# A change to a kernel

A Trainium2 kernel in Tile. Each change is traced through the code before it is run; then its result is given, and at the end why.

## The inputs

From the reference program:

~~~python
D_MODEL = 1024
BATCH = 1
SEQ = 1024
DEPTH = 1
DSA_PATTERNS = ((128, 1), (512, 4), (2048, 16))
DSA_GROUPS = 3
DSA_HEADS = 8
DSA_HEAD_DIM = 64
DSA_WIDTH = DSA_HEADS * DSA_HEAD_DIM
DSA_BLOCK = 128
ROPE_THETA = 10000.0
GDN_HEADS = 8
GDN_KEY_DIM = 64
GDN_VAL_DIM = 64
GDN_K_WIDTH = GDN_HEADS * GDN_KEY_DIM
GDN_V_WIDTH = GDN_HEADS * GDN_VAL_DIM
GDN_CONV = 4
GDN_CHUNK = 64
NORM_EPS = 1e-6
IN_SIZES = (
    DSA_GROUPS * 3 * DSA_WIDTH,
    DSA_WIDTH,
    2 * GDN_K_WIDTH + GDN_V_WIDTH,
    GDN_V_WIDTH,
    GDN_HEADS,
    GDN_HEADS,
    D_MODEL,
    D_MODEL,
)
IN_WIDTH = sum(IN_SIZES)
kernel_name = 'hybrid_dilated_attn_gated_deltanet_block'
_drawn_inputs = setup_inputs
def setup_inputs(seed: int = 0) -> dict:
    key = jax.random.key(seed)
    ks = jax.random.split(key, 12)
    f32 = jnp.float32
    x = jax.random.normal(ks[0], (BATCH, SEQ, D_MODEL), f32)
    norm_w = 1.0 + 0.05 * jax.random.normal(ks[1], (DEPTH, D_MODEL), f32)
    w_in = jax.random.normal(ks[2], (DEPTH, D_MODEL, IN_WIDTH), f32) * D_MODEL ** -0.5
    conv_w = jax.random.normal(ks[3], (DEPTH, GDN_CONV, 2 * GDN_K_WIDTH + GDN_V_WIDTH), f32) * GDN_CONV ** -0.5
    a_log = jnp.log(jax.random.uniform(ks[4], (DEPTH, GDN_HEADS), f32, 1.0, 16.0))
    dt_bias = 0.5 * jax.random.normal(ks[5], (DEPTH, GDN_HEADS), f32)
    gdn_norm_w = 1.0 + 0.05 * jax.random.normal(ks[6], (DEPTH, GDN_VAL_DIM), f32)
    w_up_a = jax.random.normal(ks[7], (DEPTH, DSA_WIDTH, D_MODEL), f32) * DSA_WIDTH ** -0.5
    w_up_b = jax.random.normal(ks[8], (DEPTH, GDN_V_WIDTH, D_MODEL), f32) * GDN_V_WIDTH ** -0.5
    w_out = jax.random.normal(ks[9], (DEPTH, D_MODEL, D_MODEL), f32) * D_MODEL ** -0.5
    final_norm_w = 1.0 + 0.05 * jax.random.normal(ks[10], (D_MODEL,), f32)
    return {'x': x, 'norm_w': norm_w, 'w_in': w_in, 'conv_w': conv_w, 'a_log': a_log,
            'dt_bias': dt_bias, 'gdn_norm_w': gdn_norm_w, 'w_up_a': w_up_a, 'w_up_b': w_up_b,
            'w_out': w_out, 'final_norm_w': final_norm_w}
def setup_inputs(seed=0):
    import zlib
    import numpy as np
    out = dict(_drawn_inputs(seed))
    spreads = {}
    factors = {'gdn_norm_w': 3.654}
    for name, (base, spread) in spreads.items():
        noise = np.random.default_rng([zlib.crc32(name.encode()), seed]).standard_normal(out[name].shape)
        drawn = base * np.exp(spread * noise) if base else spread * noise
        out[name] = jnp.asarray(drawn.astype(out[name].dtype))
    for name, factor in factors.items():
        out[name] = (out[name] * factor).astype(out[name].dtype)
    return out
~~~

## The kernel

This version passes the check below. Parts that the changes do not touch are left out, as marked.

~~~python
from contextlib import ExitStack
import numpy as np
import concourse.bass as bass
import concourse.tile as tile
from concourse import mybir
from concourse._compat import with_exitstack
F32 = mybir.dt.float32
F16 = mybir.dt.float16
BF16 = mybir.dt.bfloat16
AF = mybir.ActivationFunctionType
ALU = mybir.AluOpType
AX = mybir.AxisListType
PSUM = bass.MemoryType.PSUM
S = 1024
# ... lines 15 to 43 left out
def hybrid_block(ctx: ExitStack, tc: tile.TileContext, A):
    nc = tc.nc
    V, SC, PE, GP = nc.vector, nc.scalar, nc.tensor, nc.gpsimd
    def STT(out, in0, scalar, in1, op0, op1, eng=None):
        (eng or V).scalar_tensor_tensor(out, in0, scalar, in1, op0=op0, op1=op1)
    def TT(out, in0, in1, op, eng=None):
        (eng or V).tensor_tensor(out, in0, in1, op)
# ... lines 51 to 53 left out
    def bank(tag, bufs):
        return ps.tile([128, 512], F32, name=f"ps_{tag}", tag=tag, bufs=bufs)
    start = [ctx.enter_context(ExitStack()) for _ in range(2)]
    wst = ctx.enter_context(tc.tile_pool(name="wst", bufs=1))
    sp = start[0].enter_context(tc.tile_pool(name="start", bufs=1))
# ... lines 59 to 77 left out
    ident = part(128)
    normw = part(KT)
    later = part(128)
    upto = part(128)
# ... lines 82 to 88 left out
    gnw = part(1)
# ... lines 90 to 99 left out
    V.tensor_scalar(nw16, normw, H_SCALE, None, op0=ALU.mult)
    first = base.tile([128, 1], F32, name="first")
    SC.activation(first, epsc, AF.Sqrt)
    def load_w(src, c, n=256, eng=None):
# ... lines 104 to 112 left out
    def mm3_steps(out, w, mov, ks=range(KT), first=True, last=True):
# ... lines 114 to 116 left out
        for i, k in enumerate(ks):
            PE.matmul(out, lhsT=wh(k), rhs=mh(k), start=first and i == 0, stop=False, skip_group_check=True)
            PE.matmul(out, lhsT=wh(k), rhs=ml(k), start=False, stop=False, skip_group_check=True)
            PE.matmul(out, lhsT=wl(k), rhs=mh(k), start=False, stop=last and i == len(ks) - 1,
                      skip_group_check=True)
# ... lines 122 to 125 left out
    def proj(w, ct, hf, out):
        hi, lo = w
        p = bank("mm", 3)
        cs, ts = slice(ct * 128, ct * 128 + 128), slice(hf * 512, hf * 512 + 512)
# ... lines 130 to 136 left out
    class Feed:
# ... lines 138 to 140 left out
        def add(self, name, src, gen):
            self.units.append((name, src, gen))
        def later(self, n, fn):
# ... lines 144 to 147 left out
        def fetch(self, src, tiles, at):
            for c in range(2):
                with tc.high_priority():
                    st = load_w(src, c)
                if at:
                    self.later(at[c], lambda st=st, c=c: self.split(st, *tiles, c))
                else:
                    self.split(st, *tiles, c)
        def prefetch(self, i, at):
            if i < len(self.units) and i not in self.w:
                self.w[i] = unit_tiles()
                self.fetch(self.units[i][1], self.w[i], at)
        def step(self):
# ... lines 161 to 169 left out
            if self.left == 0:
                assert next(self.cur, "end") == "end"
                self.done.add(self.units[len(self.done)][0])
# ... lines 173 to 192 left out
    def add_squares(i, acc, c):
        eng = GP
        for k in (4 * c, 4 * c + 2):
            dst = acc if k == 0 else sp.tile([128, 2, 256], F32, name="sq", tag="sq", bufs=2)
            SC.activation(dst, xs[i][:, k:k + 2], AF.Square)
            if k:
                TT(acc, acc, dst, ALU.add, eng)
        if c:
            TT(acc[:, 0], acc[:, 0], acc[:, 1], ALU.add, eng)
    def new_acc(i):
        return xt[:, i, 0:512].rearrange("p (a b) -> p a b", a=2)
    def rstd(i, acc):
        pr = bank("G", 2)
        for tt in range(2):
            PE.matmul(pr[:, tt:tt + 1], lhsT=acc[:, 0, tt * 128:tt * 128 + 128], rhs=ones[:, 0:1],
                      start=(tt == 0), stop=True, skip_group_check=True)
        r = rr[:, 2 * i:2 * i + 2]
        SC.activation(r, pr[:, 0:2], AF.Sqrt, bias=epsc, scale=1.0 / D)
        V.reciprocal(r, r)
        TT(diag, ident[:, None, :].to_broadcast([128, 2, 128]), r[:, :, None].to_broadcast([128, 2, 128]), ALU.mult)
    def spread(i):
        pb = bank("G", 2)
        PE.matmul(pb[:, :256], lhsT=ones, rhs=diag.rearrange("p a b -> p (a b)"), start=True, stop=True)
        return pb
    def scale_x(i, pb, c, eng=None):
        for k in range(4 * c, 4 * c + 4):
            x = xs[i][:, k]
            STT(x, x, nw16[:, k:k + 1], pb[:, :256], ALU.mult, ALU.mult, eng)
    def split_h(i, c, n=4):
        for k in range(4 * c, 4 * c + 4, n):
            x, hl = xs[i][:, k:k + n], [h[:, k:k + n, i * 256:i * 256 + 256] for h in (h_hi, h_lo)]
            SC.copy(hl[0], x)
            TT(hl[1], x, hl[0], ALU.subtract)
    def quarter(p, w, ct, i):
        cs, ts = slice(ct * 128, ct * 128 + 128), slice(i * 256, i * 256 + 256)
        mm3(p[:, i % 2 * 256:i % 2 * 256 + 256], (lambda k: w[0][:, k, cs], lambda k: w[1][:, k, cs]),
            (lambda k: h_hi[:, k, ts], lambda k: h_lo[:, k, ts]), first=(i % 2 == 0))
    def rstd_rows(t):
        for c in range(2):
            junk = sp.tile([128, 2, 256], F32, name="sq", tag="sq", bufs=2).rearrange("p a b -> p (a b)")
            SC.activation(junk, xt[:, t, 512 * c:512 * c + 512], AF.Square, accum_out=ss[:, 2 * t + c:2 * t + c + 1])
        s0, s1 = ss[:, 2 * t:2 * t + 1], ss[:, 2 * t + 1:2 * t + 2]
        SC.activation(s0, s0, AF.Identity, bias=epsc, scale=1.0 / D)
        SC.activation(s1, s1, AF.Sqrt, bias=s0, scale=1.0 / D)
        V.reciprocal(s1, s1)
    def scale_rows(t):
        for c in range(2):
            x, n = xt[:, t, 512 * c:512 * c + 512], nwr[:, 512 * c:512 * c + 512]
            STT(x, x, ss[:, 2 * t + 1:2 * t + 2], n, ALU.mult, ALU.mult)
    def turn_rows(t):
        pts = [bank("G", 2), bank("G", 2)]
        for k in range(KT):
            PE.transpose(pts[k // 4][:, k % 4 * 128:k % 4 * 128 + 128], xt[:, t, 128 * k:128 * k + 128], ident)
        return pts
    def split_rows(t, pts, cs=(0, 1)):
        for c in cs:
# ... lines 249 to 251 left out
            STT(lo, p, H_SCALE, hi, ALU.mult, ALU.subtract)
    def rows_product(ps_, w, t, c):
        ts = slice(t * 128, t * 128 + 128)
        for a, b in ((0, h_hi), (0, h_lo), (1, h_hi)):
            for ct in range(2):
                for k in range(4 * c, 4 * c + 4):
                    PE.matmul(ps_[ct][:, ts], lhsT=w[a][:, k, ct * 128:ct * 128 + 128], rhs=b[:, k, ts],
                              start=(a == 0 and b is h_hi and t == 0 and k == 0), stop=(a == 1 and k == KT - 1),
                              skip_group_check=True)
    src = [A["w"][att_unit(2, 0, i)] for i in range(2)]
    w_first = [unit_tiles(), unit_tiles()]
    stage = [load_w(src[0], c, eng=nc.sync) for c in range(2)]
# ... lines 264 to 267 left out
    stage += [load_w(src[1], c, eng=nc.sync) for c in range(2)]
# ... lines 269 to 272 left out
    qk = [[bank("mm", 3), bank("mm", 3)], [bank("S", 2), bank("S", 2)]]
    ss = base.tile([128, 8], F32, name="ss0")
    with tc.manual_schedule(engines={nc.vector.engine, nc.scalar.engine}):
# ... lines 276 to 280 left out
        V.tensor_scalar(wq[0][:, 0:4], stage[0], W_SCALE, None, op0=ALU.mult)
# ... lines 282 to 333 left out
        V.tensor_copy(hide_b, hide64)
        V.tensor_copy(ident_b, ident)
        V.tensor_scalar(cw, convw, 0.5 * P_SCALE, None, op0=ALU.mult)
        q = [bank("mm", 3), bank("O", 1)]
        for ct in range(2):
            quarter(q[ct], wq, ct, 2)
# ... lines 340 to 343 left out
    def new_oT(br, ct, pool):
        n = 2 if ct < 2 else 3
        oT[br, ct] = pool.tile([128, S], F32, name=f"oT{br}{ct}", tag=f"oT{br}{n}", bufs=n)
    dram = {}
    for g in (1, 2):
        for hs in range(2):
            dram[g, hs] = tc.dram_tile([S, 264], F32, name=f"og{g}{hs}")
    kp_ = ctx.enter_context(ExitStack())
    kp = kp_.enter_context(tc.tile_pool(name="keys", bufs=1, side="right"))
    kT = [kp.tile([128, 16, 64], F32, name=f"kT{c}") for c in range(4)]
# ... lines 354 to 357 left out
    tabs = rp.tile([128, 2, S], F32, name="tabs")
# ... lines 359 to 362 left out
    def rope_evict(p, ct, offset=None):
        with tc.high_priority(offset=offset):
            x = rp.tile([128, 512], F32, name="rx", tag=f"rx{ct}", bufs=2)
            SC.copy(x, p)
        return x
    def rope_half(g, pt, hf, ab, offset=0):
        d = DIL[g]
        ts = slice(hf * 512, hf * 512 + 512)
        with tc.high_priority(offset=offset):
            cos, sin = tabs[:, 0, ts], tabs[:, 1, ts]
            for n, (u, v, op) in (("A", (0, 1, ALU.subtract)), ("B", (1, 0, ALU.add))):
# ... lines 374 to 379 left out
                ov = o.rearrange("p (n r) -> p r n", r=d)
                nn = 512 // d
                dst = [pt[n + x].rearrange("p (r n) -> p r n", r=d)[:, :, hf * nn:hf * nn + nn]
                       for x in "hl"]
                SC.copy(dst[0], ov)
                TT(dst[1], ov, dst[0], ALU.subtract)
    def rope_out(pt, pieces):
        with tc.high_priority():
            for name, dst in pieces:
                for hd in range(4):
                    for o in dst(hd):
                        nc.sync.dma_start(out=o, in_=pt[name][32 * hd:32 * hd + 32])
    def rope_tiles():
        return {n: rp.tile([128, S], F16, name=f"pc{n}", tag=f"pc{n}", bufs=1) for n in ("Ah", "Al", "Bh", "Bl")}
    def rope_unit(g, tiles, what):
        def gen(w):
            pt = rope_tiles()
            pieces = pieces_of(tiles(), what)
            for hf in range(2):
                ab = []
                def out(p):
                    ab.append(rope_evict(p, len(ab)))
                    if len(ab) == 2:
                        rope_half(g, pt, hf, ab)
                        if hf == 1:
                            rope_out(pt, pieces)
                for ct in range(2):
                    yield from proj(w, ct, hf, out)
        return gen
    def rope_first(g, ws, pieces):
        pts = [rope_tiles(), {}]
        for n in "AB":
            both = ap.tile([128, 2, S], F16, name=f"pk{n}", tag="Vh" if n == "A" else "Vl", bufs=2)
            pts[1][n + "h"], pts[1][n + "l"] = both[:, 0], both[:, 1]
        for pt, banks in zip(pts, qk):
            rope_half(g, pt, 0, [rope_evict(p, ct, 0) for ct, p in enumerate(banks)], 0)
        ab = [q, [bank("S", 2), bank("S", 2)]]
        for i, u in ((2, 1), (3, 0), (3, 1)):
            for ct in range(2):
                quarter(ab[u][ct], ws[u], ct, i)
        for pt, banks in zip(pts, ab):
            rope_half(g, pt, 1, [rope_evict(p, ct) for ct, p in enumerate(banks)])
        for pt, pc in zip(pts, pieces):
            rope_out(pt, pc)
    def qk_tiles():
        return (ap.tile([128, 4, S], F16, name="Qs", tag="Qs", bufs=2),
                ap.tile([128, 4, S], F16, name="Ks", tag="Ks", bufs=2),
                ap.tile([128, 4, S], F16, name="Kl", tag="Kl", bufs=2))
# ... lines 428 to 445 left out
    def v_unit(g, tiles):
        def gen(w):
# ... lines 448 to 451 left out
            for jj in range(4):
                p = bank("mm", 3)
                for u in range(2):
                    j = 2 * jj + u
                    for i, _ in enumerate(mm3_steps(
                            p[:, u * 256:u * 256 + 256], (lambda k: tok(g, h_hi, k, j), lambda k: tok(g, h_lo, k, j)),
                            (lambda k: wh[:, k], lambda k: wl[:, k]), first=(u == 0))):
                        if u == 1 and i == KT - 1:
                            with tc.high_priority():
# ... lines 461 to 463 left out
                                STT(vl, p, H_SCALE * P_SCALE, vh, ALU.mult, ALU.subtract)
# ... lines 465 to 468 left out
    def att_run(g, hs, ts, pace):
        Q, K, Kl, Vh, Vl = ts
# ... lines 471 to 477 left out
        def scores(s):
# ... lines 479 to 485 left out
            psc = bank("S", 2)
            ks = slice(kb[0] * 128, kb[0] * 128 + 128 * nk)
            qs = slice(j * 128, j * 128 + 128)
            for u in range(2):
                hd = 2 * u + par
                out = psc[:, u * 256:u * 256 + 128 * nk]
                PE.matmul(out, lhsT=Q[:, hd, qs], rhs=K[:, hd, ks], start=(u == 0), stop=False,
                          skip_group_check=True)
                PE.matmul(out, lhsT=Q[:, hd, qs], rhs=Kl[:, hd, ks], start=False, stop=True,
                          skip_group_check=True)
            P = ap.tile([128, 2, 256], F32, name="sm", tag="sm", bufs=2)
            Ps[s] = P
            for u in range(2):
                hd = 2 * u + par
                with tc.high_priority():
                    V.tensor_tensor_reduce(P[:, u, :128 * nk], psc[:, u * 256:u * 256 + 128 * nk], mask,
                                           -cexp, -NEG, ALU.add, ALU.min, accum_out=osb[:, 256 + hd:257 + hd])
# ... lines 503 to 506 left out
        def turn(s):
            nk = len(blocks(steps[s][0]))
            P = Ps.pop(s)
            pt = bank("G", 2)
            for u in range(2):
                for i in range(nk):
                    c = (u * nk + i) * 128
                    PE.transpose(pt[:, c:c + 128], P[:, u, i * 128:i * 128 + 128], ident)
            n = 256 * nk
            th = ap.tile([128, 512], F16, name="th", tag="th", bufs=2)
            tl = ap.tile([128, 512], F16, name="tl", tag="tl", bufs=2)
            with tc.high_priority():
                SC.copy(th[:, :n], pt[:, :n])
                TT(tl[:, :n], pt[:, :n], th[:, :n], ALU.subtract)
            ths[s] = th, tl
        def values(s):
# ... lines 523 to 525 left out
            th, tl = ths.pop(s)
            if par == 0:
                pos[j] = bank("O", 1)
            po = pos[j]
            for u in range(2):
                hd = 2 * u + par
                out = po[:, hd * 64:hd * 64 + 64]
                vs = slice(hd * 64, hd * 64 + 64)
                for i, b in enumerate(kb):
                    c = slice((u * nk + i) * 128, (u * nk + i) * 128 + 128)
                    PE.matmul(out, lhsT=th[:, c], rhs=Vh[:, b, vs], start=(hd == 0 and i == 0), stop=False,
                              skip_group_check=True)
                    PE.matmul(out, lhsT=th[:, c], rhs=Vl[:, b, vs], start=False, stop=False,
                              skip_group_check=True)
                    PE.matmul(out, lhsT=tl[:, c], rhs=Vh[:, b, vs], start=False, stop=(i == nk - 1),
                              skip_group_check=True)
# ... lines 542 to 544 left out
            SC.copy(osb[:, :256], po[:, :256])
            if g == 1:
                dst = dram[g, hs].rearrange("(n r) c -> r n c", r=4)[j // 2, 128 * (j % 2):128 * (j % 2) + 128]
                nc.scalar.dma_start(out=dst, in_=osb)
# ... lines 549 to 567 left out
    def combine(hs, j, osb):
        rows = slice(j * 128, j * 128 + 128)
        og = ap.tile([128, 2, 264], F32, name="og", tag="og", bufs=2)
        for i, g in enumerate((1, 2)):
            nc.sync.dma_start(out=og[:, i], in_=dram[g, hs][rows])
        md = ap.tile([128, 3, 8], F32, name="md", tag="md", bufs=2)
        V.tensor_copy(md[:, 0], osb[:, 256:264])
        V.tensor_copy(md[:, 1:3], og[:, :, 256:264])
# ... lines 576 to 580 left out
        TT(sml, md[:, :, :4], mx[:, 0:1].to_broadcast([128, 3, 4]), ALU.subtract)
        SC.activation(f, sml, AF.Exp, scale=-1.0)
        TT(sml, f, md[:, :, 4:8], ALU.mult)
        TT(mx[:, 1], sml[:, 0], sml[:, 1], ALU.add)
        TT(mx[:, 1], mx[:, 1], sml[:, 2], ALU.add)
        V.reciprocal(mx[:, 2], mx[:, 1])
        STT(f, f, 1.0 / H_SCALE, mx[:, 2:3].to_broadcast([128, 3, 4]), ALU.mult, ALU.mult)
        def hv(x):
            return x.rearrange("p (h v) -> p h v", v=64)
        for i, src in ((1, og[:, 0, :256]), (2, og[:, 1, :256]), (0, osb[:, :256])):
            TT(hv(src), hv(src), f[:, i, :, None].to_broadcast([128, 4, 64]), ALU.mult)
        acc = ap.tile([128, 256], F32, name="acc", tag="acc", bufs=2)
        TT(acc, og[:, 0, :256], og[:, 1, :256], ALU.add)
        TT(acc, acc, osb[:, :256], ALU.add)
        def turn_out():
            pt = bank("G", 2)
            for c in range(2):
                PE.transpose(pt[:, c * 128:c * 128 + 128], acc[:, c * 128:c * 128 + 128], ident)
            for c in range(2):
                SC.copy(oT["a", 2 * hs + c][:, rows], pt[:, c * 128:c * 128 + 128])
# ... lines 601 to 605 left out
    STT(wbas[:, :, 16:32], wba, W_SCALE, wbas[:, :, 0:16], ALU.mult, ALU.subtract)
# ... lines 607 to 609 left out
    def gate_unit(i, out):
        br, u = ("a", i) if i < 4 else ("b", i - 4)
        def gen(w):
            for c in range(2):
                for hf in range(2):
                    def take(p):
                        with tc.high_priority():
                            out(br, 2 * u + c, hf, p)
                    yield from proj(w, c, hf, take)
        feed.add(("gate", i), A["w"][U_GATE + i], gen)
    def gate_spill(br, dt, hf, p):
        if hf == 0:
            gsp[br, dt] = tc.dram_tile([128, S], F32, name=f"gsp{br}{dt}")
        t = gpool[0].tile([128, 512], F32, name="gst", tag=gpool[1], bufs=2)
        SC.activation(t, p, AF.Tanh, scale=0.5 * P_SCALE)
        nc.sync.dma_start(out=gsp[br, dt][:, hf * 512:hf * 512 + 512], in_=t)
    def gate_keep(pool, tag, bufs):
        def f(br, dt, hf, p):
            if hf == 0:
                sig[br, dt] = pool().tile([128, S], F32, name=f"sg{br}{dt}", tag=tag, bufs=bufs)
            SC.activation(sig[br, dt][:, hf * 512:hf * 512 + 512], p, AF.Tanh, scale=0.5 * P_SCALE)
        return f
    sets = [(g, hs) for g in (2, 1, 0) for hs in range(2)]
    tiles = {}
# ... lines 634 to 639 left out
    for s in sets:
        src = [A["w"][att_unit(*s, i)] for i in range(3)]
        if s != sets[0]:
            feed.add(("q",) + s, src[0], rope_unit(s[0], tiles_of(s), 0))
            feed.add(("k",) + s, src[1], rope_unit(s[0], tiles_of(s), 1))
        feed.add(("v",) + s, src[2], v_unit(s[0], tiles_of(s)))
# ... lines 646 to 661 left out
    pctx = ctx.enter_context(ExitStack())
    pp_ = pctx.enter_context(tc.tile_pool(name="gpre", bufs=1))
    gpool[:] = pp_, "gst"
    def conv_unit(hb, what, dst_of, then=None):
        def gen(w):
            for c in range(2):
                cidx = 4 * what + 2 * hb + c
                dst = dst_of(c)
                last = []
                for hf in range(2):
                    def take(p):
                        with tc.high_priority():
                            xc = pp_.tile([128, 515], F32, name="xc", tag="xc", bufs=2)
                            if hf == 0:
                                V.memset(xc[:, 0:3], 0.0)
                            else:
                                V.tensor_copy(xc[:, 0:3], last[0][:, 512:515])
                            SC.copy(xc[:, 3:515], p)
                            a = pp_.tile([128, 512], F32, name="ca", tag="ca", bufs=2)
                            SC.activation(a, p, AF.Copy, scale=cw[:, cidx, 3:4])
                            for j in (2, 1, 0):
# ... lines 683 to 695 stand in the diff
        conv_unit(hb, 1, lambda c, hb=hb: kT[2 * hb + c])
    ba = pp_.tile([128, 8, 16], F32, name="ba")
    pba = bank("mm", 3)
    for t in range(8):
        tk = slice(t * 128, t * 128 + 128)
        for k in range(KT):
            PE.matmul(pba[:, t * 32:t * 32 + 32], lhsT=h_hi[:, k, tk], rhs=wbas[:, k], start=(t == 0 and k == 0),
                      stop=False, skip_group_check=True)
            PE.matmul(pba[:, t * 32:t * 32 + 16], lhsT=h_lo[:, k, tk], rhs=wbas[:, k, 0:16], start=False,
                      stop=(k == KT - 1), skip_group_check=True)
        feed.tick(1)
# ... lines 707 to 714 stand in the diff
    V.reciprocal(beta, beta)
    TT(gg, ba[:, :, 8:16], dtb[:, None, :].to_broadcast([128, 8, 8]), ALU.add)
    STT(tmpa, gg, -1.0, gg, ALU.mult, ALU.max)
    SC.activation(tmpa, tmpa, AF.Exp, scale=-1.0)
    SC.activation(tmpa, tmpa, AF.Ln, bias=onec)
    STT(gg, gg, 0.0, tmpa, ALU.max, ALU.add)
    ea = pp_.tile([128, 8], F32, name="ea")
# ... lines 722 to 734 stand in the diff
    ones64 = pp_.tile([128, 64], F32, name="ones64")
    V.memset(ones64, 1.0)
# ... lines 737 to 744 stand in the diff
    feed.run(att_run(*sets[-1], tiles[sets[-1]], ATT_PACE_LAST))
    att.close()
    gctx = ctx.enter_context(ExitStack())
    gp = gctx.enter_context(tc.tile_pool(name="gdn", bufs=1, side="right"))
    p2_ = pctx.enter_context(tc.tile_pool(name="gpre2", bufs=1))
    def bc(x, n):
        return x[..., None].to_broadcast(list(x.shape) + [n])
# ... lines 752 to 758 stand in the diff
    rk = gp.tile([128, 8, 8], F32, name="rk")
# ... lines 760 to 765 stand in the diff
        if post != 1.0:
            V.tensor_scalar(dst, dst, post, None, op0=ALU.mult)
    def heads_h2(x):
        return x.rearrange("p t (q e) -> p t e q", e=2)
    def decay(hb):
        gh = heads_h2(gg[:, :, 4 * hb:4 * hb + 4])
        for t in range(8):
            gm = p2_.tile([128, 2, 2, 64], F32, name="gm", tag="gm", bufs=2)
            TT(gm, bc(gh[:, t], 64), upto64[:, None, None, :].to_broadcast([128, 2, 2, 64]), ALU.mult)
            if t == 0:
                feed.tick(2)
            p = bank("G", 2)
            PE.matmul(p[:, :256], lhsT=later, rhs=gm.rearrange("p a b c -> p (a b c)"), start=True, stop=False)
            PE.matmul(p[:, :256], lhsT=ident_b, rhs=hide_b[:, None, :].to_broadcast([128, 4, 64]),
                      start=False, stop=True)
            SC.activation(E[hb][:, t].rearrange("p a b c -> p (a b c)"), p[:, :256], AF.Exp)
            feed.tick(2)
    kd_d = tc.dram_tile([8, 128, 8, 64], F32, name="kd_d")
    kds = []
    def spill_keys(hb, t0, p):
        hs = slice(4 * hb, 4 * hb + 4)
# ... lines 787 to 789 left out
        with tc.high_priority():
            TT(kd, p.rearrange("p (t h c) -> p t h c", t=2, c=64), bc(eGl[:, t0:t0 + 2, hs], 64), ALU.mult)
        nc.sync.dma_start(out=kd_d[t0:t0 + 2, :, hs].rearrange("t p h c -> p t h c"), in_=kd)
    def sumsq(hb, src, dst, take=None):
        for t0 in range(0, 8, 2):
            p = bank("S", 2)
            for t in (0, 1):
                for c in range(2):
                    o = (2 * t + c) * 128
                    PE.transpose(p[:, o:o + 128],
                                 src[2 * hb + c][:, 2 * (t0 + t):2 * (t0 + t) + 2].rearrange("p c i -> p (c i)"), ident)
            if take:
                take(hb, t0, p)
            with tc.high_priority():
                SC.activation(p, p, AF.Square)
                V.tensor_reduce(dst[:, t0:t0 + 2], p.rearrange("p (t h c) -> p t h c", t=2, c=64), AX.X, ALU.add)
            feed.tick(2)
    def pairs(hb, src, dst):
        for t0 in (0, 4):
            for h2 in range(2):
                p = bank("G", 2)
                rows = slice(64 * h2, 64 * h2 + 64)
                for tt in range(4):
                    for c in range(2):
                        for c2 in range(2):
                            ch = 2 * (t0 + tt) + c2
                            o = (tt * 2 + c) * 64
                            PE.matmul(p[64 * c2:64 * c2 + 64, o:o + 64], lhsT=kT[2 * hb + c][rows, ch],
                                      rhs=src[2 * hb + c][rows, ch], start=(tt == 0 and c == 0), stop=True,
                                      skip_group_check=True)
                fl = lambda x: x[:, t0:t0 + 4, h2].rearrange("p t q i -> p t (q i)")
                with tc.high_priority():
                    TT(fl(dst), p.rearrange("p (t m) -> p t m", t=4), fl(E[hb]), ALU.mult)
                feed.tick(2)
    def keys_side(hb):
        hsl = slice(4 * hb, 4 * hb + 4)
        sumsq(hb, kT, kss, spill_keys)
# ... lines 827 to 832 stand in the diff
        pairs(hb, kT, MT[hb])
        m_d = tc.dram_tile([4, 32, 32, 32], F32, name=f"m_d{hb}")
        for kb in range(4):
            b = kb % 2
            nc.sync.dma_start(out=m_d[kb].rearrange("n j i -> j n i"),
                              in_=MT[hb][32 * kb:32 * kb + 32].rearrange("p t e q i -> p (t e q) i")[:, :, 32 * b:32 * b + 32])
        feed.tick(4)
        pp = bank("G", 2)
        PE.transpose(pp[0:64, 0:128], pack.rearrange("p a t h -> p (a t h)"), ident)
        packT = p2_.tile([64, 128], F32, name="packT", tag="packT", bufs=1)
        SC.copy(packT, pp[0:64, 0:128])
        sc_d = tc.dram_tile([2, 4, 32, 32], F32, name=f"sc_d{hb}")
        for i in range(2):
            nc.sync.dma_start(out=sc_d[i].rearrange("k n i -> n k i"),
                              in_=packT[32 * i:32 * i + 32].rearrange("p (k i) -> p k i", i=32))
        bsc = p2_.tile([128, 2, 32], F32, name="bsc", tag="bsc", bufs=2)
        nc.sync.dma_start(out=bsc, in_=sc_d.rearrange("a k n i -> (k n) a i"))
        return m_d, bsc
    def solve(hb, m_d, bsc):
        As = p2_.tile([128, 32, 32], F32, name="As", tag="As", bufs=1)
        nc.sync.dma_start(out=As.rearrange("p j i -> p (j i)"), in_=m_d.rearrange("k n j i -> (k n) (j i)"))
# ... lines 854 to 856 left out
        GP.memset(X, 0.0)
        GP.memset(X.rearrange("p a b -> p (a b)")[:, ::33], 1.0)
        for k in range(31):
            n = 31 - k
            tmp = p2_.tile([128, 256], F32, name="stmp", tag="stmp", bufs=1)
            tv = tmp[:, :(k + 1) * n].rearrange("p (a b) -> p a b", b=n)
            TT(tv, As[:, k:k + 1, k + 1:].to_broadcast([128, k + 1, n]),
               X[:, :k + 1, k:k + 1].to_broadcast([128, k + 1, n]), ALU.mult)
            TT(X[:, :k + 1, k + 1:], X[:, :k + 1, k + 1:], tv, ALU.subtract)
        T1 = p2_.tile([128, 32, 32], F32, name="T1", tag="As", bufs=1)
        STT(T1, X.rearrange("p j i -> p i j"), -1.0, bsc[:, 1, :, None].to_broadcast([128, 32, 32]),
# ... lines 868 to 873 left out
    def merge(hb, u_d, t_d):
        U = MT[hb]
        T1p = p2_.tile([128, 8, 4, 32], F32, name="T1p", tag="T1p", bufs=1)
        for kb in range(4):
# ... lines 878 to 881 left out
            nc.sync.dma_start(out=U[32 * kb:32 * kb + 32].rearrange("p t e q i -> p (t e q) i")[:, :, 32 * b:32 * b + 32],
                              in_=u_d[kb].rearrange("n j i -> j n i"))
        def left(t):
            py = bank("S", 2)
            for h in range(4):
                for c2 in range(2):
                    r = 64 * c2
                    PE.matmul(py[r + 32:r + 64, h * 32:h * 32 + 32],
                              lhsT=U[r:r + 32, t, h // 2, h % 2, 32:64], rhs=T1p[r:r + 32, t, h],
                              start=(h == 0), stop=True, skip_group_check=True)
            Y = p2_.tile([128, 4, 32], F32, name="Y", tag="Y", bufs=MERGE_LAG + 1)
            bh = brk[:, t, 4 * hb:4 * hb + 4].rearrange("p (q e) -> p e q", e=2)
            for c2 in range(2):
                r = slice(64 * c2 + 32, 64 * c2 + 64)
                with tc.high_priority():
                    TT(Y[r].rearrange("p (e q) i -> p e q i", e=2),
                   py[r, :128].rearrange("p (e q i) -> p e q i", e=2, q=2), bc(bh[r], 32), ALU.mult)
            return Y
        def right(t, Y):
            pu = bank("O", 1)
            for h in range(4):
                for c2 in range(2):
                    r = 64 * c2
                    PE.matmul(pu[r:r + 32, h * 32:h * 32 + 32], lhsT=Y[r + 32:r + 64, h],
                              rhs=U[r + 32:r + 64, t, h // 2, h % 2, 32:64],
                              start=(h == 0), stop=True, skip_group_check=True)
            for c2 in range(2):
                r = slice(64 * c2, 64 * c2 + 32)
                with tc.high_priority():
                    SC.copy(U[r, t, :, :, 32:64], pu[r, :128].rearrange("p (e q i) -> p e q i", e=2, q=2))
# ... lines 912 to 919 left out
    def values(hb):
        def then(c, vT):
            h0 = 4 * hb + 2 * c
            def turn(t0):
                p = bank("O", 1)
                for tt in range(4):
                    PE.transpose(p[:, tt * 128:tt * 128 + 128],
                                 vT[:, 2 * (t0 + tt):2 * (t0 + tt) + 2].rearrange("p c i -> p (c i)"), ident)
                with tc.high_priority():
                    TT(Rv[:, t0:t0 + 4, h0:h0 + 2], p.rearrange("p (t h v) -> p t h v", t=4, v=64),
                       bc(beta[:, t0:t0 + 4, h0:h0 + 2], 64), ALU.mult)
            feed.later(V_LAG, lambda: turn(0))
            feed.later(V_LAG + 3, lambda: turn(4))
        conv_unit(hb, 2, lambda c: p2_.tile([128, 16, 64], F32, name="vT", tag="vT", bufs=2), then)
    for hb in range(2):
        values(hb)
        gate_unit(3 + hb, gate_spill)
    for hb in range(2):
        conv_unit(hb, 0, lambda c, hb=hb: qT[2 * hb + c])
    gate_unit(5, gate_spill)
    side, solved = [], []
    for hb in range(2):
        decay(hb)
    for hb in range(2):
# ... lines 944 to 951 left out
    for hb in range(2):
# ... lines 953 to 957 left out
        pairs(hb, qT, E[hb])
        sumsq(hb, qT, rq[:, :, 4 * hb:4 * hb + 4])
    feed.until(("gate", 5))
    assert not feed.late
    at, U = E, MT
    pctx.close()
    cctx = ctx.enter_context(ExitStack())
    cp = cctx.enter_context(tc.tile_pool(name="chain", bufs=1, side="right"))
    fp = ctx.enter_context(tc.tile_pool(name="fin", bufs=1))
    fpb = ctx.enter_context(tc.tile_pool(name="finb", bufs=1))
    osp = {}
    zs = {}
    def z_unit(br, u, take):
        def gen(w):
            for c in range(2):
                for hf in range(2):
                    def out(p):
                        take(br, 2 * u + c, hf, p)
                    yield from proj(w, c, hf, out)
        feed.add(("z", br, u), A["w"][U_Z + 2 * (br == "b") + u], gen)
    def z_silu(out, p):
        with tc.high_priority():
            th = fp.tile([128, 512], F32, name="zt", tag="zt", bufs=1)
            SC.activation(th, p, AF.Tanh, scale=0.5 * P_SCALE)
            STT(out, th, 1.0, p, ALU.add, ALU.mult)
    def z_now(br, ct, hf, p):
        ts = slice(hf * 512, hf * 512 + 512)
        gate = fp.tile([128, 512], F32, name="zs", tag="zs", bufs=2)
        z_silu(gate, p)
        STT(gate, gate, 0.5 * P_SCALE * H_SCALE, oT[br, ct][:, ts], ALU.mult, ALU.mult)
        if hf == 0:
            pool, n = (o2, 2) if ct in (1, 2) else (o3, 3)
            osp[br, ct] = pool.tile([128, 2, S], F16, name=f"os{br}{ct}", tag=f"oT{br}{n}", bufs=n)
        n = osp[br, ct]
        SC.copy(n[:, 0, ts], gate)
        TT(n[:, 1, ts], gate, n[:, 0, ts], ALU.subtract)
    def z_keep(br, ct, hf, p):
        if hf == 0:
            zs[ct] = fpb.tile([128, S], F32, name=f"zb{ct}", tag="oTb", bufs=5)
        z_silu(zs[ct][:, hf * 512:hf * 512 + 512], p)
    for u in range(2):
        z_unit("a", u, z_now)
    for u in range(2):
        z_unit("b", u, z_keep)
    gpool[:] = fp, "gst"
# ... lines 1003 to 1068 stand in the diff
    for hf in range(2):
# ... lines 1070 to 1078 stand in the diff
            sc = 0.5 * P_SCALE * H_SCALE
            SC.activation(n[:, 0, ts], zs[ct][:, ts], AF.Copy, scale=sc)
            STT(n[:, 1, ts], zs[ct][:, ts], sc, n[:, 0, ts], ALU.mult, ALU.subtract)
            feed.tick(2)
    feed.until(("gate", 6))
    cctx.close()
    gctx.close()
    kp_.close()
    fp2 = ctx.enter_context(tc.tile_pool(name="fin2", bufs=1))
    NR = 10
    gate_unit(7, gate_keep(lambda: fp2, "sgk", 2))
    for br, dt in sorted(gsp, key=lambda x: x[::-1]):
        sig[br, dt] = fp2.tile([128, S], F32, name=f"sg{br}{dt}", tag="sg2", bufs=NR)
        nc.sync.dma_start(out=sig[br, dt], in_=gsp[br, dt])
    m_hi = base.tile([128, KT, S], F16, name="m_hi", tag="h_hi")
    m_lo = base.tile([128, KT, S], F16, name="m_lo", tag="h_lo")
    wo_hi = fp2.tile([128, KT, D], F16, name="wo_hi")
    wo_lo = fp2.tile([128, KT, D], F16, name="wo_lo")
    def up_unit(u):
        def gen(w):
            wh, wl = w
            for c in range(2):
                dt = 2 * u + c
                cs = slice(c * 128, c * 128 + 128)
                if u < 2:
                    uu = 2 * u + c
                    us = slice(uu * 256, uu * 256 + 256)
                    feed.fetch(A["w_out"][uu], [wo_hi[:, :, us], wo_lo[:, :, us]], (10, 13))
                for hf in range(2):
                    ts = slice(hf * 512, hf * 512 + 512)
                    for bi, br in enumerate("ab"):
                        p = bank("S", 2) if bi == 0 else bank("mm", 3)
                        for i, _ in enumerate(mm3_steps(
                                p, (lambda k: wh[:, k, cs], lambda k: wl[:, k, cs]),
                                (lambda k: osp[br, k - 4 * bi][:, 0, ts], lambda k: osp[br, k - 4 * bi][:, 1, ts]),
                                ks=range(4 * bi, 4 * bi + 4))):
                            if i == 3:
                                STT(sig[br, dt][:, ts], sig[br, dt][:, ts], 1.0, p, ALU.add, ALU.mult)
                            if i == 3 and bi:
                                m = sig["a", dt][:, ts]
                                TT(m, m, sig["b", dt][:, ts], ALU.add)
                                sc = 0.5 * P_SCALE * H_SCALE
                                SC.activation(m_hi[:, dt, ts], m, AF.Copy, scale=sc)
                                STT(m_lo[:, dt, ts], m, sc, m_hi[:, dt, ts], ALU.mult, ALU.subtract)
                            yield
        feed.add(("up", u), A["w_up"][u], gen)
# ... lines 1125 to 1129 left out
    for t in range(8):
        tk = slice(t * 128, t * 128 + 128)
# ... lines 1132 to 1137 left out
        for c, (c0, c1) in enumerate(zip(edges, edges[1:])):
            cs = slice(c0, c1)
            p = bank("mm", 3)[:, :c1 - c0]
            mm3(p, (lambda k: m_hi[:, k, tk], lambda k: m_lo[:, k, tk]),
                (lambda k: wo_hi[:, k, cs], lambda k: wo_lo[:, k, cs]))
            STT(xr[:, cs], p, P_SCALE, xr[:, cs], ALU.mult, ALU.add)
            SC.activation(junk[:, :c1 - c0], xr[:, cs], AF.Square, accum_out=ss[:, min(c, 1):min(c, 1) + 1])
            if c:
                TT(ss[:, 0:1], ss[:, 0:1], ss[:, 1:2], ALU.add)
# ... lines 1147 to 1150 left out
        V.reciprocal(r, ss[:, 2:3])
        if t < 7:
            STT(xr, xr, r, fw, ALU.mult, ALU.mult)
            nc.sync.dma_start(out=A["out"][tk], in_=xr)
        else:
            V.tensor_scalar(y[:, :640], y[:, :640], r, None, op0=ALU.mult)
# ... lines 1157 to 1159 left out
def _constants():
    f = np.float32
    p = np.arange(128)
    same = (p[:, None] // 64) == (p[None, :] // 64)
# ... lines 1164 to 1174 left out
    ang = (np.arange(S, dtype=f)[:, None] * inv[None, :]).astype(f).astype(np.float64)
# ... lines 1176 to 1195 left out
    for hb in range(2):
# ... lines 1197 to 1202 left out
def _layout(x, norm_w, w_in, conv_w, a_log, dt_bias, gdn_norm_w, w_up_a, w_up_b, w_out, final_norm_w):
# ... lines 1204 to 1206 left out
    rows = lambda v: np.broadcast_to(np.asarray(v).reshape(1, -1), (128, np.asarray(v).size))
    cons = np.concatenate([
# ... lines 1209 to 1212 left out
        rows(np.asarray(a_log)[0]),
        rows(np.asarray(dt_bias)[0]),
# ... lines 1215 to 1220 left out
    return {
# ... lines 1222 to 1224 left out
        "nwr": c(rows(norm_w)),
# ... lines 1226 to 1231 left out
        "fnw": c(rows(final_norm_w)),
    }
def kernel(**inputs):
# ... lines 1235 to 1240 left out
    aps["out"] = nc.dram_tensor("out_0", (S, D), F32, kind="ExternalOutput").ap()
# ... lines 1242 to 1244 left out
    return r.results[0]["out_0"].reshape(1, S, D)
~~~

## The check

Each version is built for the chip and then run in the instruction-level simulator with its race detector on. The run must end, and the outputs must be finite and agree with the reference within bounds. A version can fail by a data race, a semaphore race, a deadlock, NaN or inf, wrong values, a read of memory that it has not written, or a refusal by the build. The simulator fills memory that was never written with NaN and refuses most reads of bytes that still belong to an earlier tile. Tile gives a tile its slot at its first write; tiles of one tag take their slots in the order in which the code first writes them, while other ready work may be reordered; a deadlock over slots is found when the kernel is built.

## Change 1, to the kernel above

~~~diff
--- before.py
+++ after.py
@@ -683,13 +683,24 @@
                                 STT(a, xc[:, j:j + 512], cw[:, cidx, j:j + 1], a, ALU.mult, ALU.add)
                             th = pp_.tile([128, 512], F32, name="cth", tag="cth", bufs=1)
                             SC.activation(th, a, AF.Tanh)
-                            STT(dst[:, 8 * hf:8 * hf + 8].rearrange("p c i -> p (c i)"), th, 1.0, a,
-                                ALU.add, ALU.mult)
+                            if hb == 0:
+                                STT(dst[:, 8 * hf:8 * hf + 8].rearrange("p c i -> p (c i)"), th, 1.0, a,
+                                    ALU.add, ALU.mult)
+                            else:
+                                dv = dst[:, 8 * hf:8 * hf + 8].rearrange("p (t c) i -> p t c i", c=2)
+                                tv, av = [x.rearrange("p (t c i) -> p t c i", c=2, i=64) for x in (th, a)]
+                                for b in range(2):
+                                    STT(dv[:, :, b], tv[:, :, 1 - b], 1.0, av[:, :, 1 - b], ALU.add, ALU.mult)
                         last.append(xc)
                         if hf == 1 and then:
                             then(c, dst)
                     yield from proj(w, c, hf, take)
         feed.add(("gdn", hb, what), A["w"][gdn_unit(hb, what)], gen)
+    def by_chunk(dst, x, hbs=(0, 1)):
+        for hb in hbs:
+            for b in range(2):
+                r = slice(64 * b, 64 * b + 64)
+                V.tensor_copy(dst[r, :, b ^ hb], x[r, :, 4 * hb:4 * hb + 4])
     gate_unit(1, gate_spill)
     gate_unit(2, gate_spill)
     for hb in range(2):
@@ -707,8 +718,8 @@
     pv = pba[:, :256].rearrange("p (t c) -> p t c", c=32)
     SC.activation(ba, pv[:, :, 16:32], AF.Copy, scale=P_SCALE)
     STT(ba, pv[:, :, 0:16], P_SCALE, ba, ALU.mult, ALU.add)
-    beta = kp.tile([128, 8, 8], F32, name="beta")
-    gg = kp.tile([128, 8, 8], F32, name="gg")
+    bg = kp.tile([128, 2, 8, 8], F32, name="bg")
+    beta, gg = bg[:, 0], bg[:, 1]
     tmpa = pp_.tile([128, 8, 8], F32, name="tmpa")
     SC.activation(beta, ba[:, :, 0:8], AF.Exp, scale=-1.0)
     V.tensor_scalar(beta, beta, 1.0, None, op0=ALU.add)
@@ -722,13 +733,11 @@
     SC.activation(ea, alog, AF.Exp)
     STT(gg, gg, -1.0, ea[:, None, :].to_broadcast([128, 8, 8]), ALU.mult, ALU.mult)
     eG = kp.tile([128, 8, 8], F32, name="eG")
+    eGs = kp.tile([128, 8, 2, 4], F32, name="eGs")
     eGl = kp.tile([128, 8, 8], F32, name="eGl")
     dec = kp.tile([128, 8, 2, 4], F32, name="dec")
     feed.tick(5)
     pg = bank("G", 2)
-    ggf = gg.rearrange("p t h -> p (t h)")
-    PE.matmul(pg[:, 0:64], lhsT=upto, rhs=ggf, start=True, stop=True, skip_group_check=True)
-    PE.matmul(pg[:, 64:128], lhsT=later, rhs=ggf, start=False, stop=True, skip_group_check=True)
     gx = pp_.tile([128, 8, 2, 8], F32, name="gx")
     for c2 in range(2):
         V.tensor_scalar(gx[:, :, c2], gg, half_ind[:, c2:c2 + 1], None, op0=ALU.mult)
@@ -737,8 +746,17 @@
     for h2 in range(2):
         PE.matmul(pg[64 * h2:64 * h2 + 64, 128:192], lhsT=ones64,
                   rhs=gx.rearrange("p t c (q e) -> p (t c) q e", e=2)[:, :, :, h2],
+                  start=True, stop=True, skip_group_check=True)
+    hi4 = bg[:, :, :, 4:8]
+    for b in range(2):
+        PE.matmul(pg[64 * b:64 * b + 64, 192:256], lhsT=ident[:, 64 - 64 * b:128 - 64 * b], rhs=hi4,
                   start=False, stop=True, skip_group_check=True)
+    SC.copy(hi4, pg[:, 192:256].rearrange("p (a t h) -> p a t h", a=2, t=8))
+    ggf = gg.rearrange("p t h -> p (t h)")
+    PE.matmul(pg[:, 0:64], lhsT=upto, rhs=ggf, start=False, stop=True, skip_group_check=True)
+    PE.matmul(pg[:, 64:128], lhsT=later, rhs=ggf, start=False, stop=True, skip_group_check=True)
     SC.activation(eG.rearrange("p t h -> p (t h)"), pg[:, 0:64], AF.Exp)
+    by_chunk(eGs, eG)
     SC.activation(eGl.rearrange("p t h -> p (t h)"), pg[:, 64:128], AF.Exp)
     SC.activation(dec.rearrange("p t c q -> p (t c q)"), pg[:, 128:192], AF.Exp)
     feed.tick(ATT_LEAD)
@@ -752,7 +770,7 @@
     qT = [gp.tile([128, 16, 64], F32, name=f"qT{c}") for c in range(4)]
     E = [gp.tile([128, 8, 2, 2, 64], F32, name=f"E{hb}") for hb in range(2)]
     MT = [gp.tile([128, 8, 2, 2, 64], F32, name=f"MT{hb}") for hb in range(2)]
-    Sb = gp.tile([128, 4, 128], F32, name="Sb")
+    Sb = gp.tile([128, 4, 64], F32, name="Sb")
     GP.memset(Sb, 0.0)
     Rv = gp.tile([128, 8, 8, 64], F32, name="Rv")
     kss = gp.tile([128, 8, 4], F32, name="kss")
@@ -760,6 +778,9 @@
     rq = gp.tile([128, 8, 8], F32, name="rq")
     brk = gp.tile([128, 8, 8], F32, name="brk")
     bgk = gp.tile([128, 8, 8], F32, name="bgk")
+    rks = gp.tile([128, 8, 2, 4], F32, name="rks")
+    rqs = gp.tile([128, 8, 2, 4], F32, name="rqs")
+    bgks = gp.tile([128, 8, 2, 4], F32, name="bgks")
     def rnorm(dst, ssum, post):
         SC.activation(ssum, ssum, AF.Sqrt, bias=epsc)
         V.reciprocal(dst, ssum)
@@ -827,6 +848,8 @@
         rnorm(rk[:, :, hsl], kss, 1.0)
         TT(brk[:, :, hsl], rk[:, :, hsl], beta[:, :, hsl], ALU.mult)
         TT(bgk[:, :, hsl], brk[:, :, hsl], eG[:, :, hsl], ALU.mult)
+        by_chunk(bgks, bgk, (hb,))
+        by_chunk(rks, rk, (hb,))
         pack = p2_.tile([128, 2, 8, 4], F32, name="pack", tag="pack", bufs=1)
         for i, x in enumerate((brk, rk)):
             V.tensor_copy(pack[:, i].rearrange("p t (e q) -> p t e q", e=2), heads_h2(x[:, :, hsl]))
@@ -1003,66 +1026,81 @@
     gate_unit(6, gate_spill)
     oss = gp.tile([128, 8, 8], F32, name="oss")
     ob = Rv
-    def pv(x):
+    def hv(x):
         return x.rearrange("p (h v) -> p h v", v=64)
+    def rows(b):
+        return slice(64 * b, 64 * b + 64)
+    order = [(hb, j) for j in range(4) for hb in range(2)]
     for t in range(8):
         if t == 1:
             rnorm(rq, rq, 0.125)
+            by_chunk(rqs, rq)
         kdec = cp.tile([128, 8, 64], F32, name="kdec", tag="kdec", bufs=2)
         nc.sync.dma_start(out=kdec, in_=kd_d[t])
-        oq = cp.tile([128, 8, 64], F32, name="oq", tag="oq", bufs=1)
-        vn = cp.tile([128, 8, 64], F32, name="vn", tag="vn", bufs=2)
+        oq = cp.tile([128, 2, 4, 64], F32, name="oq", tag="oq", bufs=1)
+        vn = cp.tile([128, 2, 4, 64], F32, name="vn", tag="vn", bufs=2)
         for c2 in range(2):
             ch = 2 * t + c2
-            r = slice(64 * c2, 64 * c2 + 64)
-            z = Rv[:, 0]
+            z = cp.tile([128, 4, 64], F32, name="z", tag="z", bufs=1)
             if ch:
-                z = cp.tile([128, 8, 64], F32, name="z", tag="z", bufs=1)
-                pk, pq = [bank("S", 2), bank("S", 2)]
-                for p, src in ((pk, kT), (pq, qT)):
-                    for c in range(4):
-                        PE.matmul(p[r, c * 128:c * 128 + 128], lhsT=src[c][:, ch], rhs=Sb[:, c],
-                                  start=(c == 0), stop=True, skip_group_check=True)
+                pkq = [bank("S", 2), bank("S", 2)]
+                for i, src in enumerate((kT, qT)):
+                    for j in range(2):
+                        for n, (e, hb) in enumerate(((0, 0), (1, 1), (0, 1), (1, 0))):
+                            b, c, o = c2 ^ hb, 2 * hb + j, (2 * i + j) * 64
+                            PE.matmul(pkq[e][rows(b), o:o + 64], lhsT=src[c][rows(e), 2 * t + b], rhs=Sb[rows(e), c],
+                                      start=(i == 0 and j == 0), stop=True, skip_group_check=True)
+                ov, bv, ev = oq[:, c2], bgks[:, t, c2], eGs[:, t, c2]
                 with tc.high_priority():
-                    TT(z[r], pv(pk[r]), bc(bgk[r, t], 64), ALU.mult)
-                    TT(z[r], Rv[r, t], z[r], ALU.subtract)
-                TT(oq[r], pv(pq[r]), bc(eG[r, t], 64), ALU.mult)
-                TT(Sb, Sb, bc(dec[:, t, c2], 128), ALU.mult)
+                    for e in range(2):
+                        TT(z[:, e::2], hv(pkq[e][:, :128]), bc(bv[:, e::2], 64), ALU.mult)
+                    for hb in range(2):
+                        r = rows(c2 ^ hb)
+                        TT(z[r], Rv[r, t, 4 * hb:4 * hb + 4], z[r], ALU.subtract)
+                for e in range(2):
+                    TT(ov[:, e::2], hv(pkq[e][:, 128:256]), bc(ev[:, e::2], 64), ALU.mult)
+                TT(Sb, Sb, bc(dec[:, t, c2], 64), ALU.mult)
             else:
-                GP.memset(oq[r], 0.0)
+                GP.memset(oq[:, 0], 0.0)
+                for hb in range(2):
+                    SC.copy(z[rows(hb)], Rv[rows(hb), 0, 4 * hb:4 * hb + 4])
             feed.tick(PACE[0])
             pvn = bank("O", 1)
-            for h in range(8):
-                PE.matmul(pvn[r, h * 64:h * 64 + 64], lhsT=U[h // 4][r, t, h % 2, (h % 4) // 2], rhs=z[r, h],
-                          start=(h == 0), stop=True, skip_group_check=True)
+            for n, (hb, j) in enumerate(order):
+                r = rows(c2 ^ hb)
+                PE.matmul(pvn[r, j * 64:j * 64 + 64], lhsT=U[hb][r, t, j % 2, j // 2], rhs=z[r, j],
+                          start=(n < 2), stop=True, skip_group_check=True)
             with tc.high_priority():
-                TT(vn[r], pv(pvn[r]), bc(rk[r, t], 64), ALU.mult)
+                TT(vn[:, c2], hv(pvn[:, :256]), bc(rks[:, t, c2], 64), ALU.mult)
             feed.tick(PACE[1])
-            pS = bank("G", 2)
-            for h in range(8):
-                e = slice(64 * (h % 2), 64 * (h % 2) + 64)
-                PE.matmul(pS[e, h // 2 * 64:h // 2 * 64 + 64], lhsT=kdec[r, h], rhs=vn[r, h],
-                          start=(h < 2), stop=True, skip_group_check=True)
+            pS = [bank("G", 2), bank("G", 2)]
+            for q in range(2):
+                for hb, e in ((0, 0), (1, 1), (0, 1), (1, 0)):
+                    r, c = rows(c2 ^ hb), 2 * hb + q
+                    PE.matmul(pS[hb][rows(e), q * 64:q * 64 + 64], lhsT=kdec[r, 2 * c + e], rhs=vn[r, c2, 2 * q + e],
+                              start=(q == 0), stop=True, skip_group_check=True)
             with tc.high_priority():
-                for h2 in range(2):
-                    e = slice(64 * h2, 64 * h2 + 64)
-                    TT(Sb[e, :, e], Sb[e, :, e], pS[e, :256].rearrange("p (c v) -> p c v", v=64), ALU.add)
+                for hb in range(2):
+                    sv = Sb[:, 2 * hb:2 * hb + 2]
+                    TT(sv, sv, hv(pS[hb][:, :128]), ALU.add)
             feed.tick(PACE[2])
         po = bank("G", 2)
         for c2 in range(2):
-            r = slice(64 * c2, 64 * c2 + 64)
-            for h in range(8):
-                PE.matmul(po[r, h * 64:h * 64 + 64], lhsT=at[h // 4][r, t, h % 2, (h % 4) // 2], rhs=vn[r, h],
-                          start=(h == 0), stop=True, skip_group_check=True)
-        TT(ob[:, t], oq, pv(po), ALU.add)
-        SC.activation(oq, ob[:, t], AF.Square)
+            for n, (hb, j) in enumerate(order):
+                r, o = rows(c2 ^ hb), (4 * c2 + j) * 64
+                PE.matmul(po[r, o:o + 64], lhsT=at[hb][r, t, j % 2, j // 2], rhs=vn[r, c2, j],
+                          start=(c2 == 0 and n < 2), stop=True, skip_group_check=True)
+        oq, obt = oq.rearrange("p c h v -> p (c h) v"), ob[:, t]
+        TT(obt, oq, hv(po), ALU.add)
+        SC.activation(oq, obt, AF.Square)
         V.tensor_reduce(oss[:, t], oq, AX.X, ALU.add)
     fac = gp.tile([128, 8, 8], F32, name="fac")
-    TT(fac, rq, rq, ALU.mult)
+    rqf = rqs.rearrange("p t c h -> p t (c h)")
+    TT(fac, rqf, rqf, ALU.mult)
     STT(fac, fac, 1.0 / 64.0, oss, ALU.mult, ALU.mult)
     SC.activation(fac, fac, AF.Sqrt, bias=epsc)
     V.reciprocal(fac, fac)
-    TT(fac, fac, rq, ALU.mult)
+    TT(fac, fac, rqf, ALU.mult)
     for t in range(8):
         TT(ob[:, t], ob[:, t], bc(fac[:, t], 64), ALU.mult)
     feed.tick(OB_LAG)
@@ -1070,9 +1108,12 @@
         for ct in range(4):
             ts = slice(hf * 512, hf * 512 + 512)
             p = bank("G", 2)
+            hb, h0 = ct // 2, ct % 2 * 2
             for t in range(4):
-                PE.transpose(p[:, t * 128:t * 128 + 128],
-                             ob[:, 4 * hf + t, 2 * ct:2 * ct + 2].rearrange("p h v -> p (h v)"), ident)
+                for c2 in range(2):
+                    r, o = rows(c2 ^ hb), (2 * t + c2) * 64
+                    PE.transpose(p[:, o:o + 64], ob[r, 4 * hf + t, 4 * c2 + h0:4 * c2 + h0 + 2].rearrange("p h v -> p (h v)"),
+                                 ident[r, r])
             STT(zs[ct][:, ts], p, gnw, zs[ct][:, ts], ALU.mult, ALU.mult)
             n = osp["b", ct] if ("b", ct) in osp else fpb.tile([128, 2, S], F16, name=f"osb{ct}", tag="oTb", bufs=5)
             osp["b", ct] = n
~~~

### Trace

1. The hunks in order.
- `conv_unit`: for `hb == 1` the two 64-token chunks of each tile `t` are swapped in `dst` (kT, qT, vT), by two STT on 3-D views. New helper `by_chunk`.
- `beta`, `gg` become halves of one tile `bg` [128,2,8,8].
- New `eGs`; the `upto`/`later` matmuls into `pg` (tag G) move down.
- The `dec` matmuls get `start=True`; two new ident matmuls into `pg[:, 192:256]` swap partition halves of `hi4`; `SC.copy` writes back; `by_chunk(eGs, eG)`.
- `Sb` shrinks to [128,4,64]; new `rks`, `rqs`, `bgks`, filled in `keys_side` and at `t == 1`.
- Chain: `pkq` two S banks, `pvn` one O bank, `pS` two G banks, `po` one G bank; `pkq`, `pvn` and `po` are addressed by `rows(c2 ^ hb)`, `pS` by `rows(e)`.
- Final transposes split into 64-column pieces of `p` (tag G).

2. Conv swap. `dv[:, :, b]` is [128,4,64] and takes `tv`, `av` at `1 - b`. So for `hb == 1`, kT slot `2t+b` holds true chunk `2t+1-b`. In `sumsq` and `values.turn` the transposes then put true chunk `b ^ 1` on rows `b`. The halo `xc` is taken before the swap and is unaffected.

3. `pg` flags. `gx` reads `gg` before the swap (Tile orders `SC.copy(hi4, ...)` behind that read), so `dec[:, t, c2]` stays in true chunk order. The first PE writes are now `pg[0:64,128:192]` and `pg[64:128,128:192]`, each `start=True`, on quadrants 0-1 and 2-3. Per the Trainium skill, "PSUM — Partial Sum Buffer", a first matmul clears the written-bits of the whole bank on its quadrants, and later ones overwrite where bits are clear. Columns 192:256, 0:64, 64:128 are each written once with `start=False`, so they overwrite.

4. The swap itself. `lhsT=ident[:, 64:128]` for `b = 0` gives out row m = `hi4[64+m]`; `b = 1` gives `hi4[m]`. `hi4` is [128,2,8,4] = 64 columns, matching `pg[..., 192:256]`. All these matmuls contract over 128 partitions, one row tile. `upto`/`later` read `ggf` after the copy, so `eG`, `eGl` for heads 4-7 are in swapped rows, as `kT` is. `decay`, `values` and `brk` read swapped `gg`/`beta` for heads 4-7, consistent with step 2.

5. `by_chunk`: `dst[r, :, b ^ hb] = x[r, :, 4hb:4hb+4]`. hb=0 fills (rows0,c0),(rows1,c1); hb=1 fills (rows0,c1),(rows1,c0). All four cells are written. Slot `c2` on rows `b` holds head group `hb = b ^ c2`, true chunk `c2`. `rqs` is filled at `t == 1` and first read after the loop. `bgks`, `rks` are filled for both `hb` only if `keys_side` runs twice; its call is in lines left out.

6. `pkq`, trip ch=1 (t=0, c2=1). For i=j=0: (e,hb)=(0,0) writes `pkq[0][rows 1, 0:64]`, (1,1) `pkq[1][rows 0]`, (0,1) `pkq[0][rows 0]`, (1,0) `pkq[1][rows 1]`, each `start=True` on its own bank half. Later (i,j) use columns 64, 128, 192 with `start=False`. Operands sit on `rows(e)` and the bank is `pkq[e]`, so each row tile has its own bank. `z[:, e::2]` index 2j+e is head 4hb+2j+e; `src[2hb+j][rows(e)]` is the same head. Slot `2t+b` is true chunk `c2`. Values match.

7. `pS`: operands on `rows(c2 ^ hb)`, bank `pS[hb]`, again one row tile per bank. `kdec[r, 4hb+2q+e]` pairs with `vn[r, c2, 2q+e]`; output lands at `Sb[rows(e), 2hb+q]`. Two live G tiles in `bufs=2`; `po` can be taken once one of them is released by its `TT(sv, ...)` add. With `feed.tick` absent between the pair and its reads, no third G tile intervenes.

8. `pvn` and `po`. With c2=0, n=0 is (hb0,j0): operands rows 0:64, output `pvn[0:64, 0:64]`; n=1 is (hb1,j0): operands rows 64:128, output `pvn[64:128, 0:64]`. Are these two row tiles writing one bank? They are, but always on different quadrants: row tile 0 writes partitions 0-63 only, row tile 64 partitions 64-127 only. The measured collision is per bank × quadrant, so these are apart. `start=(n < 2)` covers both halves. In `po`, c2=0 n=0,1 start both halves; c2=1 uses columns 256:512, output rows equal operand rows. No shared quadrant across row tiles here.

9. Trip ch=0: `z[rows(hb)]` copied from `Rv[rows(hb), 0, 4hb:4hb+4]`, all 128 rows; `oq[:, 0]` zeroed; `oq[:, 1]` written at ch=1. Last trip t=7, c2=1: slot 14+b ≤ 15. `TT(obt, ...)` overwrites `Rv[:, t]` after both chunks read it. `rqf`, `oss`, `ob` share the (c h) layout.

10. Final transposes. Take ct=0 (hb=0, h0=0), hf=0:
- t=0, c2=0: `in_ = ob[0:64, 0, 0:2]` [64,128], `ident[0:64,0:64]`, out `p[0:128, 0:64]`.
- t=0, c2=1: `in_ = ob[64:128, 0, 4:6]`, `ident[64:128,64:128]`, out `p[0:128, 64:128]`.
- t=1, c2=0: rows 0:64 again, out `p[:, 128:192]`, and so on to `p[:, 448:512]`.
The token order is right: column (2t+c2)·64 holds true chunk c2. For ct=2, 3 the rows flip with `c2 ^ 1`, also right.

11. Do these eight transposes share a bank across row tiles? Operands alternate between partitions 0:64 and 64:128. The Trainium skill, "TensorE: Matmul & The Clock Gate", takes the row of the tile position from the operands' start partition and has matmuls in distinct row groups run concurrently. Every one of them writes all 128 partitions, so all four quadrants, of the single tile `p = bank("G", 2)`, one bank. They are issued back to back, with disjoint columns, so no data dependency puts a wait between them; Tile gives two PE instructions queue order only, which does not separate row tiles. The Trainium skill, "PSUM — Partial Sum Buffer", states that two TensorE writes from different row tiles of one tiling mode into one bank × quadrant collide, with an error at four or more fp32 columns; here each writes 64. The removed line was a 128-partition transpose, one row tile. No printed line gives each row half its own bank, as steps 6 and 7 do, or a wait between neighbours.

12. Remaining. SBUF growth is 256 B each for four small tiles, against `Sb` and `z` shrinking by 1 KiB each. The split `TT(z[r], Rv[r, ...], z[r])` has both inputs starting on the same partition. The operand shapes of step 10 are legal: [64,128] in, [128,64] out, fp32.

13. Weighing. Layout, flags and first writes close in steps 2 to 9. `pvn` and `po` mix row tiles in a bank on disjoint quadrants, which is the lesser risk; if the detector works by bank alone they fail the same way, earlier. The final transposes mix row tiles on the same bank and the same quadrants with nothing between them, on every trip. The forecast is a PSUM bank conflict, reported as a data race.

Verdict before the run: it fails with a data race (chance of passing: 22 in 100).

### Result

The version failed with a data race.

~~~text
PsumBankConflict: PSUM bank conflict (core 0): PE WRITE(ps_G_11983) and the earlier PE WRITE(ps_G_11983) both use PSUM bank 5, partitions 0-31, and nothing orders them: the earlier instruction is PE instruction #12863 and engine PE is only synchronized with PE instructions through #12790. PSUM collision: two Tensor Engine matmuls from different row tiles (stationary operands at SBUF partitions 0 and 64, tiling mode 64x128) write the same PSUM bank quadrant (partitions 0-127 and 0-127) without ordering. The PE array runs different row tiles of one tiling mode concurrently; on trn2 this is NRT error 1004 (PSUM_COLLISION) at 4 or more fp32 columns per matmul and silently wrong sums at 1-2 columns.
Prior Instruction I-11984 :  PE Matmult wait:S[DVE_49]>=1470 out=[dt.float32@ps_G_11983_set:[[512, 128], [1, 64]]] in=[dt.float32@cons_79_set:[[715, 64], [1, 64]], dt.float32@Rv_8037_set:[[4096, 64], [1, 128]]] start_tensor_calc=True stop_tensor_calc=True is_transpose=True tile_size=(64, 128) tile_position=(0, 0) 
Current Instruction I-11985 :  PE Matmult out=[dt.float32@ps_G_11983_set+64:[[512, 128], [1, 64]]] in=[dt.float32@cons_79_set+45824:[[715, 64], [1, 64]], dt.float32@Rv_8037_set+262400:[[4096, 64], [1, 128]]] start_tensor_calc=True stop_tensor_calc=True is_transpose=True tile_size=(64, 128) tile_position=(64, 0) 
~~~

## Trying a fix

Step 11 found it. I-11984 is the `c2 = 0` transpose, operands at partition 0, and I-11985 the `c2 = 1` one, at partition 64; both write partitions 0-127 of `ps_G_11983`, bank 5. Each row half needs its own bank; `pkq` and `pS` already have this.

~~~diff
--- before.py
+++ after.py
@@ -1108,12 +1108,15 @@
         for ct in range(4):
             ts = slice(hf * 512, hf * 512 + 512)
-            p = bank("G", 2)
+            pts = [bank("G", 2), bank("G", 2)]
             hb, h0 = ct // 2, ct % 2 * 2
             for t in range(4):
                 for c2 in range(2):
-                    r, o = rows(c2 ^ hb), (2 * t + c2) * 64
-                    PE.transpose(p[:, o:o + 64], ob[r, 4 * hf + t, 4 * c2 + h0:4 * c2 + h0 + 2].rearrange("p h v -> p (h v)"),
+                    r, o = rows(c2 ^ hb), t * 64
+                    PE.transpose(pts[c2][:, o:o + 64], ob[r, 4 * hf + t, 4 * c2 + h0:4 * c2 + h0 + 2].rearrange("p h v -> p (h v)"),
                                  ident[r, r])
-            STT(zs[ct][:, ts], p, gnw, zs[ct][:, ts], ALU.mult, ALU.mult)
+            zv = zs[ct][:, ts].rearrange("p (t c i) -> p t c i", c=2, i=64)
+            for c2 in range(2):
+                STT(zv[:, :, c2], pts[c2][:, :256].rearrange("p (t i) -> p t i", i=64), gnw, zv[:, :, c2],
+                    ALU.mult, ALU.mult)
             n = osp["b", ct] if ("b", ct) in osp else fpb.tile([128, 2, S], F16, name=f"osb{ct}", tag="oTb", bufs=5)
             osp["b", ct] = n
~~~

For one `ct`, `pts[c2]` takes operands from `rows(c2 ^ hb)` only, so each bank sees one row tile; a later tile in its slot waits for the STT. Column t·64 of `pts[c2]` meets token (2t+c2)·64 through `zv`. Two G tiles fill `bufs=2` exactly, and both are read before the next pair. The chain's banks came before this message without one. What remains is a wrong value that the race hid; a pass is likely. Chance of passing: 86 in 100.

The patched version passed the check.

The run confirms the cause: with each row half in its own bank the check passes, values included; the patched version was not run on a chip. The patch cures the fault and keeps the whole change. It gives up an overlap: both G slots now serve one `ct`, so the next `ct` can first write its `pts[0]` only after the STT that reads the old one. No printed line needs the same mending.

## Why change 1 failed

The rule comes from the message and from the Trainium skill, "PSUM — Partial Sum Buffer", which agree: different row tiles of one tiling mode run concurrently and must not write one bank × quadrant unordered. The transpose before the change read all 128 partitions, a single row tile, so queue order was enough.

A chip would be harmed: at 64 fp32 columns per transpose the skill page gives error 1004 (not run on a chip).

The trace in hindsight. Step 11 decided it, and the message names the first pair of step 10.

The sizes in step 12 hold: `eGs`, `rks`, `rqs`, `bgks` are 8·2·4 fp32 = 256 B each, and `Sb` and `z` shrink by 1 KiB each.

Step 5 rested on the left-out call of `keys_side`; the right values of the patched version bear it out. The doubt of step 13 over `pvn` and `po` is settled for the checker: the patched version keeps those lines and passes, so row tiles on disjoint quadrants of one bank are accepted.

To carry over. When matmuls or transposes take operands from different row tiles, such as partitions 0 and 64, list the bank and output partitions of each row tile. Two row tiles of one tiling mode that write the same bank × quadrant with nothing ordering them can collide even with disjoint columns. Separate banks, disjoint quadrants or a wait between the two writes each keep them apart.
